# A change to a kernel

A Trainium2 kernel in raw Bass. Each change is traced through the code before it is run; then its result is given, and at the end why.

## The inputs

From the reference program:

~~~python
D_MODEL = 1024
BATCH = 1
SEQ = 256
DEPTH = 1
D_CONV = D_MODEL // 2
D_POOL = D_MODEL // 2
D_SC = D_MODEL // 2
CONV_A_K = 31
SC_K = 3
POOL_WINDOWS = (2, 4, 8, 16)
N_POOL_GROUPS = len(POOL_WINDOWS)
POOL_GROUP_DIM = D_POOL // N_POOL_GROUPS
POOL_OUT_DIM = D_MODEL // N_POOL_GROUPS
MAX_WINDOW = max(POOL_WINDOWS)
N_BRANCH = 3
PROJ_SPLITS = (D_CONV, 2 * D_CONV, 2 * D_CONV + D_POOL, 2 * D_CONV + D_POOL + D_SC,
               2 * D_CONV + D_POOL + 2 * D_SC, 2 * D_CONV + D_POOL + 3 * D_SC)
D_IN_PROJ = 2 * D_CONV + D_POOL + 3 * D_SC + N_BRANCH * D_MODEL
N_MEM = 256
XATTN_HEADS = 4
XATTN_HEAD_DIM = D_MODEL // XATTN_HEADS
MOE_GROUPS = 4
EXPERTS_PER_GROUP = 4
N_EXPERTS = MOE_GROUPS * EXPERTS_PER_GROUP
EXPERT_TOP_K = 2
D_EXPERT = D_MODEL // 4
EPS = 1e-6
GRID_W = 64
ATT_HEADS = 8
ATT_KV_HEADS = 2
ATT_HEAD_DIM = 64
ATT_Q_DIM = ATT_HEADS * ATT_HEAD_DIM
ATT_KV_DIM = ATT_KV_HEADS * ATT_HEAD_DIM
ATT_BLOCK = 128
ROPE_THETA = 10000.0
X_HEADS = 4
def setup_inputs(seed=0):
    out = dict(first_inputs(seed))
    for name, value in second_inputs(seed + 1).items():
        if name != "x":
            out[name + "_2"] = value
    return out
def setup_inputs(seed=0):
    import zlib
    import numpy as np
    out = dict(_drawn_inputs(seed))
    spreads = {}
    factors = {'pool_scale': 3.448,
     'norm_x_g': 8.0,
     'norm_mem_g': 3.503,
     'b_rg': 28.109,
     'b_re': 22.265,
     'q_norm_g_2': 8.0,
     'k_norm_g_2': 6.54,
     'conv_b_2': 3.912,
     'hg_lb_2': 2.778,
     'hg_out_norm_g_2': 3.006}
    for name, (base, spread) in spreads.items():
        noise = np.random.default_rng([zlib.crc32(name.encode()), seed]).standard_normal(out[name].shape)
        drawn = base * np.exp(spread * noise) if base else spread * noise
        out[name] = jnp.asarray(drawn.astype(out[name].dtype))
    for name, factor in factors.items():
        out[name] = (out[name] * factor).astype(out[name].dtype)
    return out
~~~

## The kernel

This version passes the check below. Parts that the changes do not touch are left out, as marked.

~~~python
from contextlib import ExitStack
import numpy as np
import concourse.bass as bass
from concourse import mybir
ALU = mybir.AluOpType
ACT = mybir.ActivationFunctionType
F32 = mybir.dt.float32
F32R = mybir.dt.float32r
BF16 = mybir.dt.bfloat16
I32 = mybir.dt.int32
AX_X = mybir.AxisListType.X
P = 128
T = 256
TT = T // P
D = 1024
DK = D // P
EPS = 1e-6
HW = 1024
RAW = 6
SPLIT = 4
UNITS = 4
EARLY = 2
SB = 3
STAT = 7
ACC = 4
# ... lines 26 to 30 left out
FF = 2816
FSTEPS = FF // 256
# ... lines 33 to 53 left out
C_FFN = C_XO2 + 4
CHUNKS = C_FFN + 3 * FSTEPS
HALVES = 2 * CHUNKS
# ... lines 57 to 59 left out
SPLIT_COUNT, SLOT, SLOT_BEFORE = [], [], []
# ... lines 61 to 76 left out
U_WO2 = U_GQA + QH + QH // 2 + sum(BETWEEN)
U_V2B = U_WO2 + 4
# ... lines 79 to 85 stand in the diff
    (1, 2), (1, 3), (2, 0), (3, 2), (2, 1), (2, 2), (2, 3), (3, 3)))
SLOTS = 5 * P
# ... lines 88 to 99 left out
    for _h in range(2):
        MOE_HALVES[down_half(_n) + _h] = (_p, 6 * _j + 4 + _h)
# ... lines 102 to 108 stand in the diff
    return sum(len(sum_tiles(x)) for x in range(k)) + i + 1
def roots(k):
    return k - sum(x < k for x in BY_COLUMNS)
def freed(n):
    return n - sum(u in ACT_UNITS for u in range(n))
# ... lines 114 to 132 left out
_at = 0
for _name, _n in (("slot", SLOTS), ("earlier", P), ("bias", 20), ("group", 4), ("base", 4), ("to_last", 4), ("row", 5)):
# ... lines 135 to 141 stand in the diff
            return ctx.enter_context(nc.sbuf_tensor(name, shape, dt))
        def sem(name):
            return ctx.enter_context(nc.semaphore(name))
        psum = ctx.enter_context(nc.psum_tensor("psum", [P, 8, 512], F32))
        raw = sb("raw", [P, RAW, HW])
        wh = sb("wh", [P, SPLIT, HW], F32R)
        wl = sb("wl", [P, SPLIT, HW], F32R)
        xT = sb("xT", [P, DK, T])
        sq_at = -(-nc.sbuf_base // 32) * 32
        sq = sb("sq", [P, DK, T])
        memn = sb("memn", [P, 2, DK, T])
        kT = sb("kT", [P, DK, T])
# ... lines 154 to 161 left out
        cden = sb("cden", [16, 2, T])
        zeros = sb("zeros", [P, P], BF16)
        eps = sb("eps", [P, 1])
        spare = sb("spare", [P, 3])
        nmax = sb("nmax", [P, 16, TT])
        negm = sb("negm", [P, 16, TT])
        ssum = sb("ssum", [P, 16, TT])
# ... lines 169 to 174 stand in the diff
        area_at = -(-nc.sbuf_base // 32) * 32
        sb("area", [P, WORK + 4 * PAIR])
# ... lines 177 to 188 left out
        act_h, act_l = (at(n, ACT_AT + i * 4 * T, [P, 2, 2, T], F32R) for i, n in enumerate(("act_h", "act_l")))
        router_h, router_l = (at(n, 10240 + i * DK * 20, [P, DK, 20], F32R) for i, n in enumerate(("router_h", "router_l")))
        def f32(ap):
            return ap.bitcast(F32)
# ... lines 193 to 198 left out
        ident = cn("ident")
# ... lines 200 to 304 left out
        asq2 = sq[:, 0:5, :]
        aqn = sq[:, 0:5, :]
        rtmp = sq[:, 5:7, :]
# ... lines 308 to 315 stand in the diff
        s_mem2 = sem("mem2_loaded")
        s_cst = sem("const_loaded")
# ... lines 318 to 320 left out
        hi_ready = sem("hi_ready")
        low_ready = sem("low_ready")
        half_done = sem("half_done")
# ... lines 324 to 326 left out
        unit_free = sem("unit_free")
# ... lines 328 to 331 left out
        cx_steps = sem("cx_steps")
        ones_set = sem("ones_set")
# ... lines 334 to 340 stand in the diff
        xg_made = sem("xg_made")
        xg_high = sem("xg_high")
# ... lines 343 to 406 left out
        sum_done = sem("sum_done")
# ... lines 408 to 433 left out
        dup_done = sem("dup_done")
        rcol_ready = sem("rcol_ready")
# ... lines 436 to 441 stand in the diff
        stored = sem("stored")
        block = ctx.enter_context(nc.Block())
        def split_count(c):
            return SPLIT_COUNT[c]
        PASS = 12
        PASS_LANDED = 16 * PASS // RAW
        assert PASS % RAW == 0 and PASS % SPLIT == 0
        class Splitter:
# ... lines 450 to 456 left out
            def skip_to(self, c):
                while c < HALVES and c in NATIVE:
                    c += 1
                self.next = c
        def two(ap):
# ... lines 462 to 469 stand in the diff
            return (4, 5, 7, 3)[i]
# ... lines 471 to 503 left out
        def _(sp):
            group_at = {}
            def load(c):
                if c in MOE_HALVES:
                    p, h = MOE_HALVES[c]
                    if p not in group_at:
                        sp.wait_ge(order_ready, 1)
# ... lines 511 to 516 left out
                sp.dma_start(raw[:, c % RAW, :], src).then_inc(landed[c % RAW], 16)
            for m in range(2):
                q = slice(4 * m, 4 * m + 4)
                sp.dma_start(xT[:, q, :], xt_in[:, q, :]).then_inc(s_x[m], 16)
            for c in range(RAW):
                load(c)
            for c in range(RAW, HALVES):
                b = c - RAW
                if b in NATIVE:
                    sp.wait_ge(half_done, b + 1)
# ... lines 527 to 535 stand in the diff
            units = UnitCount()
            def matmul(out, w, x, start, stop, **kw):
                return nc.tensor.matmul(out, w, x, start=start, stop=stop, **kw)
            def wait_raw(c):
                pe.wait_ge(landed[c % RAW], 16 * (c // RAW + 1))
            def wait_split(c):
                pe.wait_ge(low_ready, split_count(c))
            def free_bank(u):
                if u >= UNITS:
                    before = u - UNITS
                    pe.wait_ge(act_free if before in ACT_UNITS else unit_free, act_count(before) if before in ACT_UNITS else freed(before + 1))
            def three(out, a_h, a_l, b_h, b_l, start, stop, **kw):
                matmul(out, a_h, b_h, start, False, **kw)
                matmul(out, a_h, b_l, False, False, **kw)
                return matmul(out, a_l, b_h, False, stop, **kw)
# ... lines 551 to 563 left out
            def project(n, x):
                u = units.take()
                free_bank(u)
                for j in range(2):
                    c = 2 * n + j
                    wait_split(c)
                    columns(psum[:, u % UNITS, j * T:(j + 1) * T], SLOT[c], x).then_inc(half_done, 1)
            def project_rows(n, x):
                u = units.take()
                free_bank(u)
                for j in range(2):
                    c = 2 * n + j
                    wait_split(c)
                    for t in range(TT):
                        q = slice(t * P, (t + 1) * P)
                        for kk in range(DK // 2):
                            k = j * DK // 2 + kk
                            w = slice(kk * 256, (kk + 1) * 256)
                            last = three(psum[:, u % UNITS, t * 256:(t + 1) * 256], x[0][:, k, q], x[1][:, k, q],
                                         wh[:, SLOT[c], w], wl[:, SLOT[c], w], k == 0 and t == 0, k == DK - 1,
                                         skip_group_check=True)
# ... lines 585 to 627 left out
            def project_mix(n, first):
                u = units.take()
                free_bank(u)
                for j in range(2):
# ... lines 632 to 642 left out
                    last.then_inc(half_done, 1)
            def two_units(n, x, u0, wait_tile=None):
                def part(m, end=None):
# ... lines 646 to 648 left out
                    for i in range(4):
# ... lines 650 to 659 left out
                        if end == 4:
                            last.then_inc(half_done, 1)
                return part
            def stats(k, columns=False):
# ... lines 664 to 670 left out
                if columns:
                    for t in range(TT):
                        for c in tiles:
                            last = matmul(psum[:, STAT, T + t:T + t + 1], sq[:, c, t * P:(t + 1) * P],
                                          ones[:, 0:1], c == 0, c == tiles[-1])
                last.then_inc(stats_done, 1)
            def clear_sums(banks):
                pe.wait_ge(zeroed, 2)
                for b in banks:
# ... lines 680 to 686 stand in the diff
                        pe.wait_ge(sq_folded, folded(k, i))
                    elif c == 6:
                        if beside:
                            beside()
                        pe.wait_ge(sq_ready, 4 * k + 4)
                    for t in range(TT):
                        last = matmul(psum[:, b, T + t:T + t + 1], sq[:, c, t * P:(t + 1) * P], ones[:, 0:1],
                                      c == 0 and t == 0, c == 7, skip_group_check=True)
                last.then_inc(stats_done, 1)
                pe.wait_ge(cols_inverse, n + 1)
                for t in range(TT):
                    last = matmul(psum[:, b, t * P:(t + 1) * P], cols[:, 1, t:t + 1].to_broadcast([P, P]), ident,
                                  True, True)
                last.then_inc(rows_made, 1)
                if beside:
                    beside()
# ... lines 703 to 764 left out
            def project_native_rows(n, x):
                u = units.take()
                free_bank(u)
                for j in range(2):
                    c = 2 * n + j
                    wait_raw(c)
                    for t in range(TT):
                        for kk in range(DK // 2):
                            k = j * DK // 2 + kk
                            last = matmul(psum[:, u % UNITS, t * 256:(t + 1) * 256], x[:, k, t * P:(t + 1) * P],
                                          raw[:, c % RAW, kk * 256:(kk + 1) * 256], k == 0 and t == 0, k == DK - 1,
                                          skip_group_check=True)
# ... lines 777 to 969 left out
            def expert_down(n, fs):
# ... lines 971 to 975 left out
                for f in fs:
# ... lines 977 to 985 left out
                    last.then_inc(half_done, 1)
            def scatter(w):
                pe.wait_ge(y_split, max(w + 1, 3))
                for o in range(DK):
# ... lines 990 to 993 left out
                    if w == 4 and o % 2:
                        last.then_inc(sum_done, 1)
# ... lines 996 to 1011 left out
                    turn_hidden(FIRST_PASS[n] + 1)
# ... lines 1013 to 1034 stand in the diff
                        u = u0 + 2 * t + q
                        pe.wait_ge(unit_free, i * UNITS + freed(U_FFN) + u - UNITS + 1 - U_FFN)
                        for j in range(2):
                            c = c0 + 2 * q + j
                            pe.wait_ge(low_ready, i * per_pass + split_count(c))
                            columns(psum[:, u % UNITS, j * T:(j + 1) * T], SLOT[c], xg).then_inc(half_done, 1)
                    down(c0 + 4, t, i)
                passes = (count - 1) // 2
                with pe.Fori(0, passes) as i:
                    step(0, i)
                    step(1, i)
# ... lines 1046 to 1052 stand in the diff
            stats(5)
            project_rows(C_V2 + 1, yg)
# ... lines 1055 to 1083 left out
            columns(psum[:, uu % UNITS, 0:T], SLOT[c], xg).then_inc(half_done, 1)
            wait_split(c + 1)
            rows(lambda t: psum[:, uu % UNITS, T + t * P:T + (t + 1) * P],
                 SLOT[c + 1], xg).then_inc(half_done, 1)
# ... lines 1088 to 1131 left out
            def fill(i, tokens=(0, 1)):
# ... lines 1133 to 1144 left out
                else:
                    for t in tokens:
                        for kk in range(DK // 2):
                            k = j * DK // 2 + kk
                            last = matmul(psum[:, STAT, t * 256:(t + 1) * 256], x[:, k, t * P:(t + 1) * P],
                                          raw[:, c % RAW, kk * 256:(kk + 1) * 256], k == 0 and t == 0, k == DK - 1,
                                          skip_group_check=True)
# ... lines 1152 to 1193 left out
            pe.wait_ge(unit_free, freed(U_WIN2 + 14))
# ... lines 1195 to 1220 left out
            row_stats(9, lambda: clear_sums(range(3)))
            native_two(C_FFN, units.take(2))
            stats(10)
            clear_sums(range(3))
            pe.wait_ge(std_ready, roots(11))
# ... lines 1226 to 1233 stand in the diff
                return nc.scalar.activation(out, in_, f, **kw)
            act.dma_start(small[:], small_in).then_inc(s_small, 16)
            def squares(k, src, ready=None, base=0):
                for m in range(4):
                    square_part(k, m, src, ready, base)
            def square_part(k, m, src, ready=None, base=0):
                if k and m == 0:
                    act.wait_ge(stats_done, k)
                if ready is not None:
                    act.wait_ge(ready, base + m + 1)
                fn(sq[:, 2 * m:2 * m + 2, :], src[:, 2 * m:2 * m + 2, :], ACT.Square).then_inc(sq_ready, 1)
            def root(k, columns=False):
# ... lines 1246 to 1248 left out
                if columns:
                    fn(cols[:, 0, :], psum[:, STAT, T:T + TT], ACT.Sqrt, scale=1.0 / D, bias=eps[:])
# ... lines 1251 to 1257 stand in the diff
                    fn(cols[:, 0, 0:1], eps[:], ACT.Sqrt)
                fn(sq[:, 2 * m:2 * m + 2, :], bank, ACT.Square).then_inc(sq_ready, 1)
            def take_scaled(y, m, bank, gain_name, done):
                for j in range(2):
                    last = fn(y[:, 2 * m + j, :], bank[:, j, :], ACT.Copy, scale=sm(gain_name, 2 * m + j))
                last.then_inc(done, 1)
            def out_units(k, chunk, unit, gain_name, beyond):
                for m in range(4):
                    high.upto(min(2 * (chunk + m) + 5, 2 * chunk + 7) if m < 3 else beyond)
                    act.wait_ge(half_done, 2 * (chunk + m) + 2)
# ... lines 1268 to 1270 left out
            def next_input(n, k, name, base):
                for m in range(4):
                    q = slice(2 * m, 2 * m + 2)
                    act.wait_ge(x_new, base + m + 1)
                    if m:
                        for c in (2 * m, 2 * m + 1):
                            fn(xgf[:, c, :], xT[:, c, :], ACT.Copy, scale=sm(name, c)).then_inc(xg_made, 1)
# ... lines 1278 to 1280 left out
            def round_high(c, i):
                act.wait_ge(landed[c % RAW], i * PASS_LANDED + 16 * (c // RAW + 1))
                if SLOT_BEFORE[c] is not None:
                    act.wait_ge(half_done, i * PASS + (SLOT_BEFORE[c] + 1))
                nc.scalar.copy(wh[:, SLOT[c], :], raw[:, c % RAW, :]).then_inc(hi_ready, 1)
# ... lines 1286 to 1299 left out
            act.dma_start(const[:], const_in).then_inc(s_cst, 16)
            act.dma_start(memn[:, 0], memt_in).then_inc(s_mem, 16)
# ... lines 1302 to 1362 left out
            def exp(hh, scale):
# ... lines 1364 to 1366 left out
                for t in range(TT):
                    last = fn(probs[:, hh % 4, t, :], psum[:, 4 + hh % SB, t * T:(t + 1) * T], ACT.Exp,
                              scale=scale, bias=negm[:, hh, t:t + 1], accum_out=ssum[:, hh, t:t + 1])
# ... lines 1370 to 1423 left out
            def turn_high(t):
                act.wait_ge(x_turned, t + 1)
                for h in range(2):
                    fn(turn_h[:, t, h * 512:(h + 1) * 512], psum[:, turn_bank(t) + h, :], ACT.Copy,
                       scale=cols[:, 1, t:t + 1]).then_inc(turn_hi, 1)
# ... lines 1429 to 1444 left out
            def take_first(i):
                act.wait_ge(gathered, i + 1)
                out, got = first_view(i)
                nc.scalar.copy(out, got).then_inc(gather_act, 1)
            def take_other(j):
                act.wait_ge(gathered, others_gathered(j))
                out, got = other_view(j)
# ... lines 1452 to 1495 left out
            def loop_steps(first_chunk, count, step):
# ... lines 1497 to 1499 left out
                whole = passes if last < HALVES else passes - 1
# ... lines 1501 to 1559 left out
            def beside_attention(h):
# ... lines 1561 to 1566 left out
                elif h == 6:
                    for hp in range(2):
                        act.wait_ge(unit_free, freed(rec_unit + hp + 1))
                        fn(sq[:, 2 * hp:2 * hp + 2, :], mix2[:, 4 + 2 * hp:6 + 2 * hp, :], ACT.Square).then_inc(rec_sq, 1)
# ... lines 1571 to 1579 left out
            for m in range(2):
                after(C_WIN2 + 11 + m)
                place_k(m + 2)
                act.wait_ge(unit_free, freed(U_WIN2 + 22 + 3 * m + 1))
                fn(hgate[:, 2 * m:2 * m + 2, :], hgate[:, 2 * m:2 * m + 2, :], ACT.Silu).then_inc(hg_act, 1)
# ... lines 1585 to 1589 left out
            act.wait_ge(half_done, 2 * C_V2B + 2)
# ... lines 1591 to 1595 left out
            cross_first(12)
            after(C_Q2 + 3)
# ... lines 1598 to 1603 stand in the diff
                act.wait_ge(unit_free, i * 4 + freed(U_FFN + 2 * f + half + 1))
                for j in (2 * half, 2 * half + 1):
                    col = SMALL["ffn_w"] + 16 * f + 4 * j
                    fn(fconv[:, f % 2, j, :], upad2[:, f % 2, j, 1:T + 1], ACT.Identity,
                       scale=small[:, bass.ds(i * 32 + (col + 1), 1)],
                       bias=small[:, bass.ds(i * 32 + (col + 3), 1)]).then_inc(fcentre, 1)
            def ffn_silu(f, i):
                act.wait_ge(fconv_steps, i * 16 + (8 * f + 4))
                fn(fconv[:, f % 2, 0:2, :], fconv[:, f % 2, 0:2, :], ACT.Silu).then_inc(fsilu, 1)
# ... lines 1613 to 1616 left out
            def ffn_step(t, i):
                c0 = 2 * (C_FFN + 2 + 3 * t)
# ... lines 1619 to 1623 left out
                ffn_rounds(c0 + 8, i)
            after(C_FFN)
            ffn_centre(0, 0, 0)
            high.upto(2 * C_FFN + 7)
            ffn_centre(0, 1, 0)
# ... lines 1629 to 1645 stand in the diff
            nc.gpsimd.memset(apad[:, :, 0:CONV_K - 1], 0.0)
            nc.gpsimd.memset(upad[:, :, 0:PADW], 0.0)
            nc.gpsimd.memset(cpad[:, :, 0:C_K - 1], 0.0).then_inc(pads_zero, 1)
            added = [0]
            def pair(k, m):
                pool.wait_ge(sq_ready, 4 * k + m + 1)
                nc.gpsimd.tensor_tensor(sq[:, 2 * m, :], sq[:, 2 * m, :], sq[:, 2 * m + 1, :], ALU.add).then_inc(sq_folded, 1)
            def fold(k):
# ... lines 1654 to 1659 left out
                for m in range(1, n):
                    pool.wait_ge(sq_ready, 4 * k + m + 1)
                    nc.gpsimd.tensor_tensor(sq[:, 0:2, :], sq[:, 0:2, :], sq[:, 2 * m:2 * m + 2, :],
                                            ALU.add).then_inc(sq_added, 1)
                    added[0] += 1
                    pool.wait_ge(sq_added, added[0])
                nc.gpsimd.tensor_tensor(sq[:, 0, :], sq[:, 0, :], sq[:, 1, :], ALU.add).then_inc(sq_folded, 1)
# ... lines 1667 to 1670 left out
            steps = [0]
            def then(ins):
                ins.then_inc(gate_step, 1)
                steps[0] += 1
                pool.wait_ge(gate_step, steps[0])
# ... lines 1676 to 1681 left out
            then(nc.gpsimd.tensor_tensor(lprod[:, :, 0:8], lprod[:, :, 0:8], lprod[:, :, 8:16], ALU.add))
            nc.gpsimd.tensor_tensor(lsel[:], lprod[:, :, 0:4], lprod[:, :, 4:8], ALU.add).then_inc(lsel_ready, 1)
            pool.wait_ge(den_ready, 1)
            then(nc.gpsimd.tensor_tensor(w1[:], gval[:], den[:], ALU.mult))
            then(nc.gpsimd.tensor_tensor(w2[:], w1[:], ed[:], ALU.mult))
            b4 = lambda ap: ap.to_broadcast([P, TT, 4])
# ... lines 1688 to 1694 stand in the diff
            units = UnitCount()
            v = nc.vector
            upd = [0]
            links = [0]
            def link(ins):
                ins.then_inc(chain, 1)
                links[0] += 1
                dve.wait_ge(chain, links[0])
            def tt(out, a, b, op):
                return v.tensor_tensor(out, a, b, op)
            def subtract(c, i):
                dve.wait_ge(hi_ready, i * PASS + split_count(c))
                tt(wl[:, SLOT[c], :], raw[:, c % RAW, :], f32(wh[:, SLOT[c], :]), ALU.subtract).then_inc(low_ready, 1)
            rest = Splitter(subtract)
            def full(n):
                rest.upto(2 * n + 3)
                dve.wait_ge(half_done, 2 * n + 2)
# ... lines 1712 to 1719 left out
            def recip(k):
                dve.wait_ge(std_ready, roots(k) + 1)
                v.reciprocal(rstd[:, k % 4, :], std[:]).then_inc(rstd_ready, 1)
            def gain(name, m, also=None):
# ... lines 1724 to 1794 left out
            def convolve(count):
                for _ in range(count):
# ... lines 1797 to 1800 left out
                    else:
                        dve.wait_ge(conv_a, done[0] - 3)
                        ins = v.scalar_tensor_tensor(aacc[:, c, :], x, sm("conv_w", 4 * j + c), aacc[:, c, :],
# ... lines 1804 to 2016 left out
            count = psum[:, STAT, 8:12]
# ... lines 2018 to 2045 left out
            def take_first(i):
                dve.wait_ge(gathered, i + 1)
                out, got = first_view(i)
                v.tensor_copy(out, got).then_inc(gather_dve, 1)
            def take_other(j):
                dve.wait_ge(gathered, others_gathered(j))
                out, got = other_view(j)
                v.tensor_copy(out, got).then_inc(gather_dve, 1)
# ... lines 2054 to 2063 left out
            tt(dm[:], m2[:], m1[:], ALU.subtract).then_inc(dm_ready, 1)
# ... lines 2065 to 2071 left out
            link(v.tensor_reduce(gsm[:], gexp[:], AX_X, ALU.add))
            link(v.reciprocal(gval[:], gsm[:]))
            dve.wait_ge(route_exp, 2)
            link(v.tensor_scalar(den[:], ed[:], 1.0, None, ALU.add))
            v.reciprocal(den[:], den[:]).then_inc(den_ready, 1)
            in_loop = [0, 0, 0]
            def link_free(ins):
# ... lines 2079 to 2088 stand in the diff
                   f32(hid_h[:, q % 4]), ALU.subtract).then_inc(hid_split, 1)
            def sum_low(p):
# ... lines 2091 to 2117 left out
                        last = v.tensor_scalar(back[:, w, :], psum[:, 4, 0:T], mc("row", 1, w), None, ALU.is_equal)
# ... lines 2119 to 2127 left out
            def loop_steps(first_chunk, count, one, ahead):
                passes = (count - 1) // 2
                assert rest.next == 2 * (first_chunk + 2) + ahead, (rest.next, first_chunk)
                last = 2 * (first_chunk + 2 + 3 * (count - 1)) + 3
# ... lines 2132 to 2141 stand in the diff
                dve.wait_ge(sum_done, m + 1)
                q = xT[:, 2 * m:2 * m + 2, :]
                tt(q, psum[:, ACC + m, :].rearrange("p (j t) -> p j t", j=2), q, ALU.add).then_inc(x_new, 1)
# ... lines 2145 to 2149 left out
            for m in range(4):
# ... lines 2151 to 2153 left out
                last.then_inc(x_new, 1)
                upd[0] += 1
                dve.wait_ge(x_new, upd[0])
# ... lines 2157 to 2164 left out
            v.reciprocal(cols[:, 1, :], cols[:, 0, :]).then_inc(rcol_ready, 1)
# ... lines 2166 to 2200 left out
            for n, j0 in enumerate((0, 2, 4)):
# ... lines 2202 to 2204 left out
                row = psum[:, u % UNITS, 0:w * T].rearrange("p (a t) -> p a t", a=w)
# ... lines 2206 to 2209 left out
            for n, j0 in enumerate((0, 2, 4)):
# ... lines 2211 to 2214 left out
                row = psum[:, u % UNITS, 0:w * T].rearrange("p (a t) -> p a t", a=w)
# ... lines 2216 to 2256 left out
            def collect(i):
                if i:
                    dve.wait_ge(unit_free, freed(collected[0]))
                for hp in range(2):
                    dve.wait_ge(level_done, 2 * i + hp + 1)
                    u = units.take()
                    got = psum[:, u % UNITS, :].rearrange("p (h c t) -> p h c t", h=2, c=2)
# ... lines 2264 to 2281 left out
            def beside_attention(h):
# ... lines 2283 to 2294 left out
                if h == 6:
                    rest.upto(2 * C_WO2 + 1)
                    dve.wait_ge(hg_act, 2)
                    dve.wait_ge(unit_free, freed(units.n))
# ... lines 2299 to 2302 left out
                    v.reciprocal(cden[0:4, 1, :], cden[0:4, 0, :]).then_inc(rec_rstd, 1)
# ... lines 2304 to 2307 left out
                if h == 7:
                    for hp in range(2):
# ... lines 2310 to 2314 left out
                        dve.wait_ge(unit_free, freed(u + 1))
                        p = slice(4 + 2 * hp, 6 + 2 * hp)
                        link(v.tensor_copy(yh[:, p, :], q))
                        tt(yl[:, p, :], q, f32(yh[:, p, :]), ALU.subtract).then_inc(rec_ready, 1)
# ... lines 2319 to 2332 left out
            collect(3)
            later()
# ... lines 2335 to 2341 stand in the diff
                    q = slice(2 * m, 2 * m + 2)
                    dve.wait_ge(xg_high, 4 * n + m + 1)
                    tt(xl[:, q, :], xgf[:, q, :], f32(xh[:, q, :]), ALU.subtract).then_inc(xg_ready, 2)
                dve.wait_ge(rows_made, n + 1)
                for m in range(4):
                    q = slice(2 * m, 2 * m + 2)
                    dve.wait_ge(taken, first + m)
                    if name and m == 0:
                        for c in range(2):
                            link(tt(y[:, c, :], y[:, c, :], row, ALU.mult))
                            link(tt(xT[:, c, :], xT[:, c, :], y[:, c, :], ALU.add))
                            v.tensor_scalar(xgf[:, c, :], xT[:, c, :], sm(name, c), None, ALU.mult).then_inc(xg_made, 1)
                        v.nop().then_inc(x_new, 1)
                    else:
                        link(tt(y[:, q, :], y[:, q, :], two(row), ALU.mult))
                        tt(xT[:, q, :], xT[:, q, :], y[:, q, :], ALU.add).then_inc(x_new, 1)
                    upd[0] += 1
                    if name and m:
                        low(m - 1)
                        if weights and m < 3:
                            rest.upto(2 * weights + m + 1)
                v.nop().then_inc(rstd_ready, 1)
                if name:
                    low(3)
# ... lines 2366 to 2387 left out
            def side_taps(f, half, i):
                n = 8 * f + 4 * half
                for tap in (0, 2):
                    for j in (2 * half, 2 * half + 1):
# ... lines 2392 to 2396 left out
                        v.scalar_tensor_tensor(fconv[:, f % 2, j, :], upad2[:, f % 2, j, tap:tap + T], w,
                                               fconv[:, f % 2, j, :], ALU.mult, ALU.add).then_inc(fconv_steps, 1)
                        n += 1
            def ffn_pad(f, half, c, i):
                u = U_FFN + 2 * f + half
                dve.wait_ge(half_done, i * PASS + (c + 2))
                tt(upad2[:, f % 2, 2 * half:2 * half + 2, 1:T + 1], unit_view(u), two(rstd[:, 2, :]),
                   ALU.mult).then_inc(unit_free, 1)
                dve.wait_ge(unit_free, i * 4 + freed(u + 1))
# ... lines 2406 to 2412 stand in the diff
                        subtract(c, i)
            c0 = 2 * C_FFN
            rest.upto(c0 + 3)
            ffn_pad(0, 0, c0, 0)
            rest.upto(c0 + 5)
            side_taps(0, 0, 0)
            ffn_pad(0, 1, c0 + 2, 0)
# ... lines 2420 to 2422 left out
            def ffn_step(t, i):
                c0 = 2 * (C_FFN + 2 + 3 * t)
# ... lines 2425 to 2428 left out
                ffn_pad(f, 1, c0 + 2, i)
                ffn_subtract(c0 + 6, i)
                side_taps(f, 1, i)
                ffn_hidden(f, i)
                ffn_subtract(c0 + 8, i)
# ... lines 2434 to 2440 stand in the diff
    t = np.arange(T)
    def put(name, a, at=0):
        c[:a.shape[0], CONST[name] + at:CONST[name] + at + a.shape[1]] = a
    put("ident", np.eye(P))
    for i, w in enumerate(POOL_W):
        put("rcnt", np.broadcast_to(np.float32(1) / np.minimum(t[:PADW] + 1, w).astype(np.float32), (P, PADW)), PADW * i)
# ... lines 2447 to 2470 left out
def _stream(a):
# ... lines 2472 to 2476 left out
    def units(at, w, order, c0=0, cut=halves):
# ... lines 2478 to 2499 left out
    def steps(first, at, count, gate, up, down):
        for e in range(count):
            g = first if e == 0 else at + 2 + 3 * (e - 1)
            s[g], s[g + 1] = gate(e), up(e)
            s[at + 3 * count - 1 if e == count - 1 else at + 3 * e + 4] = down(e).reshape(2, P, D)
    flat = s.reshape(HALVES, P, HW)
    for e in range(EXPERTS):
        both = np.concatenate([a["w_e_gate"][0, e], a["w_e_up"][0, e]], axis=1)
# ... lines 2508 to 2513 left out
def _small(a):
# ... lines 2515 to 2529 left out
    for f in range(FSTEPS):
        for i in range(4):
            c0 = FF * (i // 2) + 256 * f + P * (i % 2)
# ... lines 2533 to 2551 left out
def kernel(**inputs):
# ... lines 2553 to 2557 left out
    arrays = {
        "stream": _stream(a),
# ... lines 2560 to 2562 left out
        "small": _small(a),
        "const": const,
# ... lines 2565 to 2575 stand in the diff
~~~

## The check

Each version is built for the chip and then run in the instruction-level simulator with its race detector on. The run must end, and the outputs must be finite and agree with the reference within bounds. A version can fail by a data race, a semaphore race, a deadlock, NaN or inf, wrong values, a read of memory that it has not written, or a refusal by the build. The simulator fills memory that was never written with NaN and refuses most reads of bytes that still belong to an earlier tile.

## Change 1, to the kernel above

~~~diff
--- before.py
+++ after.py
@@ -79,7 +79,7 @@
 U_ATT2 = U_V2B + 1 + 4
 U_XO2 = U_ATT2 + 8
 U_FFN = U_XO2 + 4
-BY_COLUMNS = (7, 9, 11)
+BY_COLUMNS = (7, 9)
 ACT_UNITS = frozenset((*range(3, 8), *range(10, 31), 43, U_K2, *range(U_WO2, U_V2B + 1), *range(U_XO2, U_FFN)))
 EXPERT_ORDER = tuple((p, j) for p, j in (
     (0, 0), (0, 1), (0, 2), (3, 0), (0, 3), (1, 0), (1, 1), (3, 1),
@@ -102,7 +102,7 @@
 assert sorted(MOE_HALVES) == list(range(2 * C_MOE, 2 * C_V2))
 def act_count(u):
     return sum(x in ACT_UNITS for x in range(u + 1))
-SUM_TILES = {0: (0, 2, 4, 6), 4: (0, 6), 5: (0, 2, 4, 6), 11: (0, 2, 4)}
+SUM_TILES = {0: (0, 2, 4, 6), 4: (0, 6), 5: (0, 2, 4, 6)}
 def sum_tiles(k):
     return SUM_TILES.get(k, (0,))
 def folded(k, i=0):
@@ -135,7 +135,7 @@
     MOE[_name] = _at
     _at += _n
 NMOE = _at
-def build(nc, stream, xt_in, memt_in, mem2t_in, small_in, const_in, mask_in, router_in, moe_in, out_t):
+def build(nc, stream, xt_in, memt_in, mem2t_in, small_in, const_in, mask_in, router_in, moe_in, gain_in, out_rows):
     ctx = ExitStack()
     with ctx:
         def sb(name, shape, dt=F32):
@@ -169,6 +169,7 @@
         rsum = sb("rsum", [P, 16, TT])
         cols = sb("cols", [P, 2, TT])
         lbt = sb("lbt", [P, 8, 8])
+        token = sb("token", [P, 5, TT])
         WORK = 12800
         ACT_AT = 8192
         PAIR = DK * T
@@ -308,8 +309,10 @@
         r = Region(0)
         upad2 = r(2, 4, T + 2)
         fconv = r(2, 4, T)
-        yF = r(DK, T)
+        y_rows = r(TT, D)
         assert r.at <= ACT_AT
+        gain_rows = kT[:].rearrange("p k t -> p (k t)")[:, 0:D]
+        sq_flat = sq[:].rearrange("p k t -> p (k t)")
         s_small = sem("small_loaded")
         s_x = [sem(f"x_loaded{m}") for m in range(2)]
         s_mem = sem("mem_loaded")
@@ -334,7 +337,12 @@
         zeroed = sem("zeroed")
         xg_ready = sem("xg_ready")
         x_new = sem("x_new")
-        y_scaled = sem("y_scaled")
+        gain_loaded = sem("gain_loaded")
+        x_rows = sem("x_rows")
+        token_sq = sem("token_sq")
+        token_bias = sem("token_bias")
+        token_root = sem("token_root")
+        out_ready = sem("out_ready")
         cols_root = sem("cols_root")
         cols_inverse = sem("cols_inverse")
         rows_made = sem("rows_made")
@@ -436,6 +444,7 @@
         fcentre = sem("fconv_centre_taps")
         fconv_steps = sem("fconv_side_taps")
         fsilu = sem("fsilu")
+        fact_high = sem("fact_high")
         fact_ready = sem("fact_ready")
         loop_chain = sem("dve_loop_chain")
         chain = sem("dve_chain")
@@ -462,8 +471,6 @@
             return ap.unsqueeze(1).to_broadcast([P, 2, T])
         def unit_view(u):
             return psum[:, u % UNITS, :].rearrange("p (j t) -> p j t", j=2)
-        def stat_bank(k):
-            return 0 if k == 11 else STAT
         def turn_bank(t):
             return (4, 2)[t]
         def first_bank(i):
@@ -527,9 +534,11 @@
                 else:
                     sp.wait_ge(low_ready, split_count(b))
                 load(c)
-            for m in range(4):
-                sp.wait_ge(x_new, 4 * 6 + m + 1)
-                sp.dma_start(out_t[:, 2 * m:2 * m + 2, :], xT[:, 2 * m:2 * m + 2, :]).then_inc(stored, 16)
+            for t in range(TT):
+                for h in range(2):
+                    half = slice(512 * h, 512 * (h + 1))
+                    sp.wait_ge(out_ready, 2 * t + h + 1)
+                    sp.dma_start(out_rows[:, t, half], y_rows[:, t, half]).then_inc(stored, 16)
             sp.wait_ge(stored, 64)
         @block.tensor
         def _(pe):
@@ -680,7 +689,7 @@
                     matmul(psum[:, ACC + b, :], zeros[:], zeros[:, 0:1].to_broadcast([P, 512]), True, True)
             def row_stats(k, beside=None):
                 n = BY_COLUMNS.index(k)
-                b = stat_bank(k)
+                b = STAT
                 pe.wait_ge(rstd_ready, k)
                 for i, c in enumerate((*sum_tiles(k), 6, 7)):
                     if c < 6:
@@ -1013,22 +1022,54 @@
             expert_down(EXPERTS - 1, (0, 1))
             for w in range(5):
                 scatter(w)
-            def steps(first_chunk, count, ready, per_pass):
+            def steps(first_chunk, count, per_pass):
                 u0 = units.n
-                def down(c0, t, i, final=False):
-                    pe.wait_ge(ready, i * 2 + (t + 1))
+                def product(a, t, k, tok, w, c, half):
+                    return matmul(psum[:, ACC + 2 * tok + half, :], a[:, t % 2, k, tok * P:(tok + 1) * P],
+                                  w[:, SLOT[c], half * 512:(half + 1) * 512], False, False, skip_group_check=True)
+                def down(c0, t, i):
+                    pe.wait_ge(fact_high, i * 2 + (t + 1))
                     for k in range(2):
-                        c = c0 + k
-                        pe.wait_ge(low_ready, i * per_pass + split_count(c))
-                        for o in range(DK):
-                            w = slice(o * P, (o + 1) * P)
-                            last = three(psum[:, ACC + o // 2, (o % 2) * T:(o % 2 + 1) * T],
-                                         wh[:, SLOT[c], w], wl[:, SLOT[c], w],
-                                         act_h[:, t % 2, k, :], act_l[:, t % 2, k, :], False, k == 1,
-                                         skip_group_check=True)
-                            if final and k == 1 and o % 2 and o < DK - 1:
-                                last.then_inc(sum_done, 1)
+                        pe.wait_ge(hi_ready, i * per_pass + split_count(c0 + k))
+                        for tok in range(TT):
+                            for half in range(2):
+                                product(act_h, t, k, tok, wh, c0 + k, half)
+                    pe.wait_ge(fact_ready, i * 2 + (t + 1))
+                    for k in range(2):
+                        for tok in range(TT):
+                            for half in range(2):
+                                product(act_l, t, k, tok, wh, c0 + k, half)
+                    for k in range(2):
+                        pe.wait_ge(low_ready, i * per_pass + split_count(c0 + k))
+                        for tok in range(TT):
+                            for half in range(2):
+                                last = product(act_h, t, k, tok, wl, c0 + k, half)
                         last.then_inc(half_done, 1)
+                def down_last(c0, t):
+                    pe.wait_ge(low_ready, split_count(c0 + 1))
+                    pe.wait_ge(fact_high, t + 1)
+                    for half in range(2):
+                        for w in (wh, wl):
+                            for k in range(2):
+                                product(act_h, t, k, 0, w, c0 + k, half)
+                    pe.wait_ge(fact_ready, t + 1)
+                    for half in range(2):
+                        for k in range(2):
+                            last = product(act_l, t, k, 0, wh, c0 + k, half)
+                        last.then_inc(sum_done, 1)
+                    for half in range(2):
+                        for a, w in ((act_h, wh), (act_h, wl), (act_l, wh)):
+                            for k in range(2):
+                                last = product(a, t, k, 1, w, c0 + k, half)
+                        last.then_inc(sum_done, 1)
+                def turn_residual():
+                    pe.wait_ge(x_new, 4 * 6)
+                    pe.wait_ge(unit_free, freed(U_FFN + 2 * count))
+                    for t in range(TT):
+                        for k in range(DK):
+                            last = nc.tensor.transpose(psum[:, 2 * t + k // 4, (k % 4) * P:(k % 4 + 1) * P],
+                                                       xT[:, k, t * P:(t + 1) * P], ident)
+                        last.then_inc(x_rows, 1)
                 def step(t, i):
                     c0 = 2 * (first_chunk + 2 + 3 * t)
                     for q in range(2):
@@ -1046,7 +1087,8 @@
                 for t in range(2 * passes, count - 1):
                     step(t, 0)
                 units.take(2 * (count - 1))
-                down(2 * (first_chunk + 3 * count - 1), count - 1, 0, final=True)
+                turn_residual()
+                down_last(2 * (first_chunk + 3 * count - 1), count - 1)
             pe.wait_ge(mem_split, 2)
             project_rows(C_V2, yg)
             pe.wait_ge(x_new, 12)
@@ -1226,8 +1268,7 @@
             clear_sums((3,))
             pe.wait_ge(act_free, act_count(U_FFN - 1))
             pe.wait_ge(xg_ready, DK * 6)
-            steps(C_FFN, FSTEPS, fact_ready, PASS)
-            row_stats(11)
+            steps(C_FFN, FSTEPS, PASS)
         @block.scalar
         def _(act):
             def fn(out, in_, f, **kw):
@@ -1251,7 +1292,7 @@
                 fn(std[:], psum[:, STAT, 0:T], ACT.Sqrt, scale=1.0 / D, bias=eps[:]).then_inc(std_ready, 1)
             def root_columns(k):
                 act.wait_ge(stats_done, k + 1)
-                fn(cols[:, 0, :], psum[:, stat_bank(k), T:T + TT], ACT.Sqrt, scale=1.0 / D, bias=eps[:]).then_inc(cols_root, 1)
+                fn(cols[:, 0, :], psum[:, STAT, T:T + TT], ACT.Sqrt, scale=1.0 / D, bias=eps[:]).then_inc(cols_root, 1)
             def square_bank(k, m, bank):
                 if m == 0:
                     act.wait_ge(stats_done, k)
@@ -1598,6 +1639,7 @@
             cross_rest(12, turn_units(U_ATT2, 4, 1))
             out_units(9, C_XO2, U_XO2, "post_x_g", 2 * C_XO2 + 7)
             next_input(1, 10, "pre_ffn_g", 20)
+            act.dma_start(gain_rows, gain_in).then_inc(gain_loaded, 16)
             after(C_FFN)
             root(10)
             def ffn_centre(f, half, i):
@@ -1629,17 +1671,17 @@
             ffn_silu(0, 0)
             after(C_FFN + 1)
             loop_steps(C_FFN, FSTEPS, ffn_step)
-            sums = [psum[:, ACC + m, :].rearrange("p (j t) -> p j t", j=2) for m in range(4)]
-            for m in range(4):
-                if m < 3:
+            fn(spare[:, 0:1], eps[:], ACT.Sqrt)
+            for t in range(TT):
+                for h in range(2):
+                    m = 2 * t + h
                     act.wait_ge(sum_done, 4 + m + 1)
-                else:
-                    act.wait_ge(half_done, HALVES)
-                square_bank(11, m, sums[m])
-            for m in range(4):
-                take_scaled(yF, m, sums[m], "post_ffn_g", y_scaled)
-                if m == 0:
-                    root_columns(11)
+                    fn(sq_flat[:, 512 * m:512 * (m + 1)], psum[:, ACC + m, :], ACT.Square,
+                       accum_out=token[:, h, t:t + 1]).then_inc(token_sq, 1)
+                act.wait_ge(token_sq, 2 * t + 2)
+                act.wait_ge(token_bias, t + 1)
+                fn(token[:, 3, t:t + 1], token[:, 1, t:t + 1], ACT.Sqrt, scale=1.0 / D,
+                   bias=token[:, 2, t:t + 1]).then_inc(token_root, 1)
         @block.gpsimd
         def _(pool):
             nc.gpsimd.memset(ones, 1.0).then_inc(ones_set, 1)
@@ -1688,7 +1730,7 @@
             nc.gpsimd.tensor_tensor(g4a[:], oh1[:], b4(w1[:]), ALU.mult)
             then(nc.gpsimd.tensor_tensor(g4b[:], oh2[:], b4(w2[:]), ALU.mult))
             nc.gpsimd.tensor_tensor(g4a[:], g4a[:], g4b[:], ALU.add).then_inc(gates_ready, 1)
-            for k in range(5, 12):
+            for k in range(5, 11):
                 fold(k)
         @block.vector
         def _(dve):
@@ -2079,10 +2121,11 @@
                 ins.then_inc(loop_chain, 1)
                 in_loop[0] += 1
                 dve.wait_ge(loop_chain, in_loop[1] + in_loop[0])
-            def hidden(b, gate, up, ready):
+            def hidden(f, gate, up, i):
                 link_free(tt(up, gate, up, ALU.mult))
-                link_free(v.tensor_copy(act_h[:, b], up))
-                tt(act_l[:, b], up, f32(act_h[:, b]), ALU.subtract).then_inc(ready, 1)
+                v.tensor_copy(act_h[:, f % 2], up).then_inc(fact_high, 1)
+                dve.wait_ge(fact_high, i * 2 + (f + 1))
+                tt(act_l[:, f % 2], up, f32(act_h[:, f % 2]), ALU.subtract).then_inc(fact_ready, 1)
             def hidden_low(q):
                 dve.wait_ge(hid_hi, q + 1)
                 tt(hid_l[:, q % 4], psum[:, 6 + q % 2, 0:T].rearrange("p (f s) -> p f s", f=2),
@@ -2132,10 +2175,10 @@
                 whole = passes if last < HALVES else passes - 1
                 before = in_loop[0]
                 with dve.Fori(0, whole) as i:
-                    in_loop[1] = i * 4
+                    in_loop[1] = i * 2
                     one(0, i)
                     one(1, i)
-                in_loop[0], in_loop[1] = before + 4 * whole, 0
+                in_loop[0], in_loop[1] = before + 2 * whole, 0
                 rest.skip_to(2 * (first_chunk + 2) + ahead + PASS * whole)
                 return whole
             for m in range(4):
@@ -2335,7 +2378,7 @@
             split_mix(1)
             def post(k, y, taken, first, name=None, weights=None):
                 n = BY_COLUMNS.index(k)
-                row = psum[:, stat_bank(k), 0:T]
+                row = psum[:, STAT, 0:T]
                 dve.wait_ge(cols_root, n + 1)
                 v.reciprocal(cols[:, 1, :], cols[:, 0, :]).then_inc(cols_inverse, 1)
                 def low(m):
@@ -2406,7 +2449,7 @@
             def ffn_hidden(f, i):
                 dve.wait_ge(fconv_steps, i * 16 + (8 * f + 8))
                 dve.wait_ge(fsilu, i * 2 + (f + 1))
-                hidden(f % 2, fconv[:, f % 2, 0:2, :], fconv[:, f % 2, 2:4, :], fact_ready)
+                hidden(f, fconv[:, f % 2, 0:2, :], fconv[:, f % 2, 2:4, :], i)
             def ffn_subtract(first, i):
                 for c in (first, first + 1):
                     if c < HALVES:
@@ -2434,7 +2477,23 @@
             whole = loop_steps(C_FFN, FSTEPS, ffn_step, 4)
             for t in range(2 * whole, FSTEPS - 1):
                 ffn_step(t, 0)
-            post(11, yF, y_scaled, 1)
+            dve.wait_ge(gain_loaded, 16)
+            for t in range(TT):
+                for h in range(2):
+                    half = slice(512 * h, 512 * (h + 1))
+                    dve.wait_ge(token_sq, 2 * t + h + 1)
+                    last = tt(y_rows[:, t, half], psum[:, ACC + 2 * t + h, :], gain_rows[:, half], ALU.mult)
+                    if h == 0:
+                        v.tensor_scalar(token[:, 2, t:t + 1], token[:, 0, t:t + 1], 1.0 / D, EPS, ALU.mult, ALU.add
+                                        ).then_inc(token_bias, 1)
+                link(last)
+                dve.wait_ge(token_root, t + 1)
+                link(v.reciprocal(token[:, 4, t:t + 1], token[:, 3, t:t + 1]))
+                dve.wait_ge(x_rows, t + 1)
+                for h in range(2):
+                    half = slice(512 * h, 512 * (h + 1))
+                    v.scalar_tensor_tensor(y_rows[:, t, half], y_rows[:, t, half], token[:, 4, t:t + 1],
+                                           psum[:, 2 * t + h, :], ALU.mult, ALU.add).then_inc(out_ready, 1)
 def _constants():
     c = np.zeros((P, NCONST), np.float32)
     p = np.arange(P)
@@ -2565,11 +2624,12 @@
         "mask": mask,
         "router": np.ascontiguousarray(router.reshape(DK, P, 20).transpose(1, 0, 2)),
         "moe": _moe_constants(a),
+        "gain": np.ascontiguousarray(np.broadcast_to(a["post_ffn_g_2"].reshape(1, D), (P, D))),
     }
     nc = _bacc.Bacc("TRN2", target_bir_lowering=False, num_devices=1)
     args = [nc.dram_tensor(k + "_in", x.shape, mybir.dt.from_np(x.dtype), kind="ExternalInput").ap() for k, x in arrays.items()]
-    out = nc.dram_tensor("out_t", (P, DK, T), F32, kind="ExternalOutput").ap()
+    out = nc.dram_tensor("out_rows", (P, TT, D), F32, kind="ExternalOutput").ap()
     build(nc, *args, out)
     r = _run(nc, [{k + "_in": x for k, x in arrays.items()}], core_ids=[0])
-    got = r.results[0]["out_t"]
-    return np.ascontiguousarray(got.transpose(1, 0, 2).reshape(D, T).T)[None]
+    got = r.results[0]["out_rows"]
+    return np.ascontiguousarray(got.transpose(1, 0, 2).reshape(T, D))[None]
~~~

### Trace

1. Hunks in order.
   - `BY_COLUMNS` and `SUM_TILES` lose 11. `build` gains `gain_in` and `out_rows`. `token` [P,5,2] is added.
   - `yF` becomes `y_rows`. `gain_rows` views `kT`, and `sq_flat` views `sq`.
   - Seven semaphores are added and `y_scaled` goes. `stat_bank` goes.
   - SP stores four pieces of `y_rows`.
   - PE `down` swaps its operands, and `down_last` and `turn_residual` are new. `row_stats(11)` goes.
   - ACT issues the gain DMA, then squares with `accum_out` and takes a per-token root.
   - Pool folds 5..10.
   - DVE `hidden` signals `fact_high`, the loop chain steps by 2, and the tail is new.
   - The host adds `gain` and reshapes the rows.

2. Constants. `roots(k)` counts members below k, so `roots(11)` is 11-2=9 with or without 11. `folded` sums k below its argument, so entry 11 never reached an earlier wait. Pool and `row_stats(11)` leave together with the ACT squares that fed them, so no `sq_ready` wait is orphaned.

3. Product shape. `product` uses `act_h[:, t % 2, k, tok*P:...]` as stationary (128 hidden × 128 tokens) and `w[:, SLOT[c], half*512:...]` as moving (128 hidden × 512 outputs). The stream packs `down(e).reshape(2, P, D)`, so half k holds hidden rows k·128 onward over all 1024 outputs. The result is tokens × 512 features, 2 KiB, one bank: ACC+2·tok+half = 4..7. Moving width 512 is the limit and is legal.

4. Accumulation. Every product has start False. `clear_sums(range(3))` and `clear_sums((3,))` write zeros over all 512 columns and 128 partitions of banks 4..7 with start True, which sets the bits. Does a missing stop matter? The Trainium skill's PSUM page says `last_mm` has no observable effect, and these matmuls pass `skip_group_check=True`. The terms are h·wh, l·wh and h·wl, the same three as before.

5. `fact_high` counts. `hidden(0,…,0)` makes it 1. Loop trip i: f=1 waits 2i+2 and f=2 waits 2i+3. For DVE, `last` = 2·C_FFN+67 exceeds HALVES = 2·C_FFN+66, so `whole` = 4. Steps 8 and 9 then wait for 10 and 11. PE runs 5 passes: `down` waits 2i+1 and 2i+2, up to 10, and `down_last` with t=10 waits 11. All values are reached.

6. The loop chain now has one link per hidden. `before` = 1. Trip 0 waits 2 and 3, trip 3 waits 8 and 9, and afterwards `in_loop[0]` = 1+8 = 9. Steps 8 and 9 wait 10 and 11. The plain `tensor_copy` to `act_h` is followed by a wait on its own `fact_high` before `act_l` reads it.

7. Could `act_h` be overwritten while PE reads it? hidden(t+1) reuses the slot of t-1. `ffn_pad(f, 1, c0 + 2, i)` first waits `half_done` for step t's second unit. PE issues that after down(t-1), and matmuls complete in program order. That wait protects both parts.

8. Weight slots. `half_done` for k=0 now fires in the third pass, after every `wh` use of both halves and `wl` of c0. The next `round_high` of that slot waits for it. Does this form a cycle? Before the first increment PE needs hi of c0+1. With four slots its predecessor is c0-3, a half of the preceding units, already counted. `fact_ready` for f=t comes from the earlier hidden. Rounds at the step's c0+8 follow the down halves c0+4 and c0+5 and are needed only by the next step. No circular wait appears in the printed lines; the first lines of `ffn_step` are left out.

9. The last down. c0 = HALVES-2, and `low_ready` is waited at `split_count(c0 + 1)`, absolute. `sum_done` had 4 increments from scatter. Four more give 5..8, matching `4 + m + 1`. The tok 0 halves each increment after their `act_l` products, and the tok 1 halves after all three terms. `half_done` stops at HALVES-2. SP waits only up to b = HALVES-7, and the ACT wait for HALVES is gone.

10. `turn_residual`. It writes banks 0..3. The wait `unit_free >= freed(U_FFN + 22)` covers the last of 22 FFN units, each released by the `ffn_pad` read; the final one is in DVE step 9, whose inputs PE has already issued. `x_new >= 24` covers the xT updates, and post 11 no longer writes xT. Tiles k=0..3 and 4..7 fill two banks per token half with feature order intact. fp32 data, `ident` and PSUM agree.

11. Bank conflicts in the tail. ACT squares bank 4+m after `sum_done`, and DVE reads that bank only after `token_sq >= m+1`. While DVE reads bank 4, ACT is on 5 and PE on 6 or 7. DVE reads banks 0/1 after `x_rows` 1, and PE's other transposes write 2/3. The PSUM page's bank rule is kept.

12. Token arithmetic. `token[:,0]` and `token[:,1]` hold the half sums. DVE writes `token[:,2]` = s0/D+EPS after `token_sq` 2t+1. ACT waits `token_sq` 2t+2 and `token_bias` t+1, then takes sqrt(s1/D+token2), the full root mean square. DVE waits `token_root`, and the reciprocal is linked before use as a scalar. `link(last)` attaches to the h=1 multiply. VectorE is strict FIFO, so the h=0 multiply is also behind that completion. Each DVE instruction has one PSUM tensor input.

13. `y_rows` sits at 2064+2048=4112 to 6160 floats, below 8192, and does not meet `fconv` or `act_h`. `sq_flat` overwrites `sq` after `root(10)` waited on `stats_done`, so PE's and Pool's uses are behind.

14. `gain_rows` reuses 4 KiB of `kT`. The DMA is issued after `out_units(9, …)` waited on `half_done` of the output projection, which PE issues after the scores that read `kT`. `next_input` waited on DVE's `x_new`. DVE waits `gain_loaded` 16 before reading. Whether a left-out view places another FFN buffer over `kT` cannot be seen.

15. Output. `out_ready` reaches 2t+h+1 per piece, and four stores give 64. `transpose(1,0,2).reshape(T,D)` yields row t·128+p. `gain` is last in both arrays and signature. `token` takes 40 bytes a partition, and the SBUF total cannot be formed.

16. Weighing. No printed line yields a failure. The riskiest access is the gain DMA into `kT`, closed by the `half_done` waits in `out_units` and by `dve.wait_ge(gain_loaded, 16)`. The remaining doubt is in omitted lines. The forecast is a pass.

Verdict before the run: it passes the check (chance of passing: 84 in 100).

### Result

The version passed the check. It also gave the right result on a Trainium2 chip.

## Why change 1 passed

A near version failed with a data race:

~~~text
PsumBankConflict: PSUM bank conflict (core 0): Activation READ(psum) and the earlier DVE READ(psum) both use PSUM bank 4, partitions 0-31, and nothing orders them: the earlier instruction is DVE instruction #1107 and engine Activation is only synchronized with DVE instructions through #1106.
Prior Instruction I-11049 : DVE TensorTensor wait:S[sum_done]>=5 out=[dt.float32@work_49_set+4112:[[12800, 128], [1, 512]]] in=[dt.float32@psum_set+2048:[[4096, 128], [1, 512]], dt.float32@kT_set:[[2048, 128], [1, 512]]] op=AluOpType.mult 
[cut]
~~~

From that version to this one:

~~~diff
--- before.py
+++ after.py
@@ -2482,8 +2482,7 @@
                 for h in range(2):
                     half = slice(512 * h, 512 * (h + 1))
-                    dve.wait_ge(sum_done, 4 + 2 * t + h + 1)
+                    dve.wait_ge(token_sq, 2 * t + h + 1)
                     last = tt(y_rows[:, t, half], psum[:, ACC + 2 * t + h, :], gain_rows[:, half], ALU.mult)
                     if h == 0:
-                        dve.wait_ge(token_sq, 2 * t + 1)
                         v.tensor_scalar(token[:, 2, t:t + 1], token[:, 0, t:t + 1], 1.0 / D, EPS, ALU.mult, ALU.add
                                         ).then_inc(token_bias, 1)
~~~

The likeliest place to break is the tail, where ScalarE and VectorE both read the new row sums in banks 4 to 7. ScalarE squares bank `ACC + m` after `act.wait_ge(sum_done, 4 + m + 1)`, and each square increments `token_sq`. VectorE multiplies the same bank only after `dve.wait_ge(token_sq, 2 * t + h + 1)`, so for every bank its read follows the completed ScalarE read. TensorE raises `sum_done` to 5, 6, 7 and 8, each time only after a bank's last product.

In the near version VectorE waited on `sum_done` with the same value as ScalarE. The message shows `wait:S[sum_done]>=5` on the VectorE multiply reading `psum_set+2048`, which is bank 4, against a ScalarE read of bank 4. Both engines were released by one increment and nothing ordered them. The later `dve.wait_ge(token_sq, 2 * t + 1)` stood after the multiply, so it guarded only the `token` read. Moving the wait in front of the multiply closes the pair.

The deciding rule is that two engines may not access one PSUM bank and quadrant at the same time, reads against reads included. It comes from the Trainium skill's PSUM page, and the message enforces it. That page reports wrong data and error 1004 for such reads on trn2; a chip run of the near version is not shown.

The trace in hindsight. The forecast was right. Step 11 decided it: VectorE reads each sum bank only after `token_sq >= m+1`, the very order that the near version lacked. The `sq` reuse in step 13 rested partly on the left-out body of `root`, and step 14 on left-out score and view lines for `kT`. The pass shows that neither gave a fault in this run. Step 8 left the first lines of `ffn_step` unseen; the run ended, so no deadlock arose there. The weighing named the gain DMA as the riskiest access, while the near version broke at the shared read of bank 4.

To carry over. When a change makes ScalarE and VectorE both read the same PSUM bank and quadrant, check that something orders one's read after the other's has completed, as the wait on `token_sq` does here; a shared wait on the producer does not order the two readers.
